# A change to a kernel

A Trainium2 kernel in raw Bass. Each change is traced through the code before it is run; then its result is given, and at the end why.

## The inputs

From the reference program:

~~~python
D_MODEL = 1024
BATCH = 1
SEQ = 1024
DEPTH = 1
N_META = 16
D_INNER = 2 * D_MODEL
D_ATTN = D_INNER // 4
D_CONV = D_INNER // 4
D_SSM = D_INNER // 2
ATTN_HEADS = 4
ATTN_QK_DIM = D_ATTN // (2 * ATTN_HEADS)
ATTN_V_DIM = 2 * ATTN_QK_DIM
SCONV_WIDTH = 3
SSM_HEAD_DIM = 64
SSM_HEADS = D_SSM // SSM_HEAD_DIM
SSM_GROUPS = 4
SSM_STATE = 128
SSM_CONV_WIDTH = 4
SSM_CONV_DIM = D_SSM + 2 * SSM_GROUPS * SSM_STATE
CHUNK = 128
N_PAD = CHUNK - N_META
NORM_EPS = 1e-5
MASK_VALUE = -1e30
IN_SPLIT_SIZES = (D_ATTN, D_ATTN, D_ATTN, D_ATTN,
                  D_CONV, D_CONV, D_CONV, D_CONV,
                  D_SSM, SSM_CONV_DIM, SSM_HEADS)
N_IN = sum(IN_SPLIT_SIZES)
IN_SPLIT_POINTS = tuple(int(s) for s in np.cumsum(IN_SPLIT_SIZES)[:-1])
kernel_name = "hybrid_diffattn_shortconv_ssd_meta"
_drawn_inputs = setup_inputs
def setup_inputs(seed: int = 0) -> dict:
    key = jax.random.key(seed)
    ks = jax.random.split(key, 16)
    nrm = jax.random.normal
    dt0 = jnp.exp(jax.random.uniform(ks[11], (DEPTH, SSM_HEADS), minval=math.log(1e-3), maxval=math.log(1e-1)))
    return {
        "x": nrm(ks[0], (BATCH, SEQ, D_MODEL), jnp.float32),
        "meta_tokens": nrm(ks[1], (N_META, D_MODEL), jnp.float32),
        "norm_w": 1.0 + 0.02 * nrm(ks[2], (DEPTH, D_MODEL), jnp.float32),
        "w_in": nrm(ks[3], (DEPTH, D_MODEL, N_IN), jnp.float32) * D_MODEL ** -0.5,
        "w_out": nrm(ks[4], (DEPTH, D_INNER, D_MODEL), jnp.float32) * D_INNER ** -0.5,
        "attn_lambda": 0.1 * nrm(ks[5], (DEPTH, 4, ATTN_QK_DIM), jnp.float32),
        "attn_norm_w": 1.0 + 0.02 * nrm(ks[6], (DEPTH, ATTN_V_DIM), jnp.float32),
        "sconv_w": nrm(ks[7], (DEPTH, SCONV_WIDTH, D_CONV), jnp.float32) * SCONV_WIDTH ** -0.5,
        "ssm_conv_w": nrm(ks[8], (DEPTH, SSM_CONV_WIDTH, SSM_CONV_DIM), jnp.float32) * SSM_CONV_WIDTH ** -0.5,
        "ssm_conv_b": 0.02 * nrm(ks[9], (DEPTH, SSM_CONV_DIM), jnp.float32),
        "ssm_a_log": jnp.log(jax.random.uniform(ks[10], (DEPTH, SSM_HEADS), minval=1.0, maxval=16.0)),
        "ssm_dt_bias": dt0 + jnp.log(-jnp.expm1(-dt0)),
        "ssm_d": 1.0 + 0.02 * nrm(ks[12], (DEPTH, SSM_HEADS), jnp.float32),
        "ssm_norm_w": 1.0 + 0.02 * nrm(ks[13], (DEPTH, D_SSM), jnp.float32),
        "final_norm_w": 1.0 + 0.02 * nrm(ks[14], (D_MODEL,), jnp.float32),
    }
def setup_inputs(seed=0):
    import zlib
    import numpy as np
    out = dict(_drawn_inputs(seed))
    spreads = {}
    factors = {'norm_w': 2.699,
     'attn_lambda': 23.9,
     'attn_norm_w': 64.0,
     'ssm_conv_b': 29.152,
     'ssm_d': 64.0,
     'ssm_norm_w': 39.976,
     'final_norm_w': 8.251}
    for name, (base, spread) in spreads.items():
        noise = np.random.default_rng([zlib.crc32(name.encode()), seed]).standard_normal(out[name].shape)
        drawn = base * np.exp(spread * noise) if base else spread * noise
        out[name] = __import__('jax').numpy.asarray(drawn.astype(out[name].dtype))
    for name, factor in factors.items():
        out[name] = (out[name] * factor).astype(out[name].dtype)
    return out
~~~

## The kernel

This version passes the check below. Parts that the changes do not touch are left out, as marked.

~~~python
import math
from contextlib import ExitStack
import numpy as np
import concourse.bass as bass
from concourse import mybir
F32 = mybir.dt.float32
F32R = mybir.dt.float32r
BF16 = mybir.dt.bfloat16
ALU = mybir.AluOpType
ACT = mybir.ActivationFunctionType
AX = mybir.AxisListType
P = 128
D = 1024
T = 1024
META = 16
L = META + T
PIECES = 3
PW = 348
LP = PIECES * PW
KD = D // P
N_IN = 7184
HEADS = 4
QK = 64
QB = T // P
CH = QB + 1
SH = 16
R = SH // HEADS
HD = 64
GW = R * HD
OB = 4
XT = D // P
KO = 2 * D // P
HALF = D // 2
EPS = 1e-5
LAM_INIT = 0.8 - 0.6 * math.exp(-0.3 * 0)
MASK = -1e30
O_TOP = 2.0 ** 64
C_Q, C_K, C_V, C_G, C_CB, C_CC, C_CH, C_GC = (512 * n for n in range(8))
C_Z, C_XS, C_B, C_C, C_DT = 4096, 5120, 6144, 6656, 7168
TILES = [(C_Q, P), (C_K, P), (C_V, P), (C_G, P), (C_XS, GW), (C_XS + P, GW), (C_B, P), (C_C, P),
         (C_Z, GW), (C_Z + P, GW), (C_CB, P), (C_CC, P), (C_CH, P), (C_GC, P)]
NT = len(TILES)
(TQ, TK, TV, TG, TXS0, TXS1, TB, TC, TZ0, TZ1, TCB, TCC, TCH, TGC) = range(NT)
PZ = TZ0 * PIECES
PPI = (NT - 2) * PIECES + QB
def first_piece(t):
    return t * PIECES if t <= TZ0 else PZ + QB + (t - TCB) * PIECES
def tile_of(p):
    return divmod(p, PIECES) if p < PZ else (TCB + (p - PZ - QB) // PIECES, (p - PZ - QB) % PIECES)
R_CW, R_CB, R_SW, R_SN, R_NW, R_AN, R_END = 0, 64, 80, 92, 100, 108, 109
def schedule(last):
    out = []
    def add(name, arg=0, d=0):
        if not (last and d):
            out.append((name, arg, d))
    def ahead(name, t, d):
        add(name, t % NT, d + t // NT)
    def half_pieces(tiles, d):
        units = []
        for t in tiles:
            for tc in range(PIECES):
                for h in range(2):
                    p = first_piece(t) + tc
                    u = []
                    if (tc, h) == (0, 0):
                        u += [("load", t + 2, d), ("split", t + 1, d)]
                        if t == TXS0:
                            u.append(("params", 0, d))
                    u.append(("project", (p, h), d))
                    if h == 1:
                        u.append(("piece", p, d))
                        if tc == PIECES - 1 and TXS0 <= t <= TC:
                            u.append(("taps", t, d))
                    if (tc, h) == (1, 0) and TXS0 < t <= TC:
                        u.append(("gate_taps", t - 1, d))
                    units.append(u)
        return units
    def filler(units, slots):
        state = [0, 0.0]
        def fill(weight=1.0):
            state[1] += weight
            while state[0] < len(units) and state[0] < len(units) * state[1] / slots - 1e-9:
                for name, arg, d in units[state[0]]:
                    if name in ("load", "split"):
                        ahead(name, arg, d)
                    else:
                        add(name, arg, d)
                state[0] += 1
        return fill
    fill = filler(half_pieces([TG, TXS0, TXS1, TB, TC], 0), sum(ATT_FILL))
    for s in range(QB + 1):
        f = ATT_FILL[s] / 3
        if s < QB:
            add("scores", (s, 0))
        if s == 0:
            add("turn_v")
        fill(f)
        if s >= 2:
            add("attn_out", s - 2)
        if s >= 1:
            add("turn", s - 1)
        if s < QB:
            add("exp", (s, 0))
        fill(f)
        if s < QB:
            add("scores", (s, 1))
            add("exp", (s, 1))
        if s >= 1 and s < QB:
            add("values", s - 1)
        if s < QB:
            add("mix", s)
        fill(f)
    add("gate_taps", TC)
    add("split", TZ1)
    add("load", TCB)
    add("load", TCC)
    add("z", 1)
    add("values", QB - 1)
    add("decay", 1)
    add("chunk", 0)
    add("z", 2)
    add("attn_out", QB - 1)
    add("store_attn")
    units = [[("z", a, 0)] for a in range(3, QB + 1)]
    units[-1].append(("split", TCB, 0))
    conv = half_pieces([TCB, TCC, TCH, TGC], 0)
    conv[-1].append(("conv", 0, 0))
    if last:
        for n in range(len(conv)):
            if ("split", TGC, 0) in conv[n]:
                conv[n].append(("out_load", 0, 0))
        conv[-1] += [("out_split", n, 0) for n in range(OB)]
        units += conv
    else:
        units += conv + half_pieces([TQ, TK, TV], 1)
    slots = LAST_FILL if last else SCAN_FILL
    fill = filler(units, sum(slots))
    for c in range(1, CH + 3):
        f = slots[c - 1] / 3
        if c < CH:
            add("chunk", c)
# ... lines 142 to 144 left out
        if c - 1 < CH:
            add("scan", c - 1)
            if 0 < c < CH - 1:
                add("carry", c)
        if c + 1 < CH:
            add("decay", c + 1)
        fill(f)
        if 1 <= c - 2 < CH:
            add("ssm_out", c - 2)
        fill(f)
    add("store_ssm")
    return out
ATT_FILL = (2, 2, 2, 2, 2, 2, 2, 2, 2)
SCAN_FILL = (1,) * 10 + (0,)
LAST_FILL = (1,) * 9 + (0, 0)
BODY = schedule(False)
LAST = schedule(True)
AHEAD = [("load", 0, 1), ("load", 1, 1), ("split", 0, 1)] + [s for s in BODY if s[2] == 1 and s[:2] not in (("load", 0), ("load", 1), ("split", 0))]
DVE_OWN = 82
class Chain:
    def __init__(self, sem, per):
        self.sem, self.per, self.base, self.n, self.before = sem, per, 0, 0, None
    def begin(self, i):
        if self.before is None:
            self.before = self.n
        self.base, self.n = self.before + i * self.per, 0
    def end(self):
        assert self.n == self.per, self.n
    def __call__(self, eng, ins):
        self.n += 1
        ins.then_inc(self.sem, 1)
        eng.wait_ge(self.sem, self.base + self.n)
def token_cols(c):
    return (0, META) if c == 0 else (META + P * (c - 1), META + P * c)
def build(nc, x, meta_tokens, norm_w, w_in, w_out, attn_lambda, attn_norm_w, sconv_w, ssm_conv_w,
# ... lines 180 to 184 left out
    with ExitStack() as ctx:
        def sb(name, shape, dt=F32):
            return ctx.enter_context(nc.sbuf_tensor(name, shape, dt))
        def sem(name):
            return ctx.enter_context(nc.semaphore(name))
# ... lines 190 to 197 left out
        def part(n):
            taken[0] += n
            return work[:, taken[0] - n:taken[0]]
# ... lines 201 to 216 left out
        y_hi = u_hi[:, :, :].rearrange("p k n -> p (k n)")[:, 0:OB * T].rearrange("p (b n) -> p b n", b=OB)
        y_lo = u_lo[:, :, :].rearrange("p k n -> p (k n)")[:, 0:OB * T].rearrange("p (b n) -> p b n", b=OB)
        wo_raw = w_raw[:, :, :, :].rearrange("p b k n -> p (b k n)").rearrange("p (b n) -> p b n", b=OB)
        wo_hi = w_hi[:, :, :, :].rearrange("p b k n -> p (b k n)").rearrange("p (b n) -> p b n", b=OB)
        wo_lo = w_lo[:, :, :, :].rearrange("p b k n -> p (b k n)").rearrange("p (b n) -> p b n", b=OB)
# ... lines 222 to 225 left out
        conv_b_s = sb("conv_b_s", [P, LP])
        conv_u = sb("conv_u", [P, 2 + LP])
        conv_g = sb("conv_g", [P, LP])
        conv_y = sb("conv_y", [P, T])
# ... lines 230 to 239 left out
        state = sb("state", [P, GW])
# ... lines 241 to 257 left out
        par_cw = sb("par_cw", [P, 4, 4])
        par_cb = sb("par_cb", [P, 4])
        par_cbh = sb("par_cbh", [P, 4])
        par_sw = sb("par_sw", [P, 3])
# ... lines 262 to 275 left out
        def few(n):
            used[0] += n
            return small[:, used[0] - n:used[0]]
# ... lines 279 to 297 left out
        ps = ctx.enter_context(nc.psum_tensor("ps", [P, 8, 512], F32))
# ... lines 299 to 344 left out
        bank_free = [sem("bank_free0"), sem("bank_free1")]
# ... lines 346 to 351 left out
        raw_free = sem("raw_free")
# ... lines 353 to 361 left out
        a_tr = sem("a_tr")
        a_t_ok = sem("a_t_ok")
        a_m_ok = sem("a_m_ok")
# ... lines 365 to 369 left out
        o_n_ok = sem("o_n_ok")
        o_tr = sem("o_tr")
        attn_ok = sem("attn_ok")
        attn_st = sem("attn_st")
        convg_ok = sem("convg_ok")
        convg_st = sem("convg_st")
# ... lines 376 to 380 left out
        x_free = sem("x_free")
# ... lines 382 to 397 left out
        y_lo_ok = sem("y_lo_ok")
        wo_lo_ok = sem("wo_lo_ok")
        out_k = sem("out_k")
        x_res = sem("x_res")
        out_bank = sem("out_bank")
        h_ok = sem("h_ok")
# ... lines 404 to 418 left out
        def _(eng):
            def load_x(r):
                if r >= 2:
                    eng.wait_ge(x_tr, r - 1)
                if r == 0:
                    eng.dma_start(prob[0][0:META, 0:D], meta_tokens).then_inc(x_in[0], 16)
                else:
                    eng.dma_start(prob[r % 2][:, 0:D], x_rows[(r - 1) * P:r * P, :]).then_inc(x_in[r % 2], 16)
# ... lines 427 to 449 left out
            x_tiles = x_rows.rearrange("(t p) d -> p t d", p=P)
            def load_out(half, k, b):
                eng.dma_start(y_raw[:, b, :], y_dram[bass.ds(k * P, P), :]).then_inc(yw_in[b], 16)
                eng.dma_start(wo_raw[:, b, :], w_out_rows[bass.ds(k * P, P), half * HALF:(half + 1) * HALF]).then_inc(yw_in[b], 16)
            def iteration(i, steps):
                for step, a, d in steps:
                    it = i + d
                    if step == "load":
                        at, by = TILES[a]
                        eng.wait_ge(w_lo_ok, it * NT + a + 1)
                        eng.dma_start(w_raw[:, a % 2, :, :], w_in_t[:, :, bass.ds(it * by + at, P)]).then_inc(w_in_ok[a % 2], 16)
                    elif step == "store_attn":
                        eng.wait_ge(attn_ok, it * QB + QB + 1)
                        eng.dma_start(y_dram[bass.ds(it * P, P), :], gate[:, META:L]).then_inc(attn_st, 16)
                    elif step == "conv":
                        eng.wait_ge(convg_ok, it + 2)
                        eng.dma_start(y_dram[bass.ds(it * P + HEADS * P, P), :], conv_y[:, :]).then_inc(convg_st, 16)
                    elif step == "decay":
                        eng.wait_ge(seg_ok, it * QB + max(a - 2, 0) + 1)
                        eng.dma_start(acum_b[:, a % 2, :, :],
                                      acum_dram[bass.ds(it * R, R), a * P:(a + 1) * P].partition_broadcast(P)).then_inc(acum_in[a % 2], 16)
                    elif step == "store_ssm":
                        eng.wait_ge(ys_ok, it * QB + QB + 1)
                        for t in range(2):
                            eng.dma_start(y_dram[bass.ds(it * GW + (2 * HEADS + t) * P, P), :], ys[:, t, :]).then_inc(ssm_st, 16)
                    elif step == "out_load":
                        eng.wait_ge(attn_st, 16 * HEADS + 16)
                        eng.wait_ge(s_done, HEADS * 2 * QB + 1)
                        eng.wait_ge(v_tr, HEADS + 1)
                        eng.wait_ge(w_lo_ok, HEADS * NT + 2)
                        for b in range(OB):
                            load_out(0, b, b)
# ... lines 482 to 484 left out
            iteration(HEADS - 1, LAST)
            def load_group(half, g):
                for b in range(OB):
                    n = half * KO + OB * g + b
                    eng.wait_ge(y_lo_ok, n - OB + 2)
                    eng.wait_ge(wo_lo_ok, n - OB + 2)
                    load_out(half, OB * g + b, b)
            eng.wait_ge(convg_st, 16 * HEADS + 16)
            eng.wait_ge(ssm_st, 32 * HEADS + 16)
            eng.wait_ge(scan_done, HEADS * CH + 1)
            eng.wait_ge(g_ok, HEADS * QB + 1)
            eng.dma_start(w_fin, final_norm_w.partition_broadcast(P)).then_inc(x_res, 16)
            with eng.Fori(1, KO // OB) as g:
# ... lines 498 to 508 left out
        def _(eng):
# ... lines 510 to 523 left out
            eng.memset(m_half[:, :], -0.5).then_inc(consts, 1)
            eng.memset(u_hi[:, :, L:LP].bitcast(F32), 0.0).then_inc(consts, 1)
            eng.memset(u_lo[:, :, L:LP].bitcast(F32), 0.0).then_inc(consts, 1)
            eng.wait_ge(consts, 8)
            def power(n, to, of, rows_=P):
                return eng.tensor_tensor(to[0:rows_, n:n + 1], of[0:rows_, n:n + 1], m_half[0:rows_, :], ALU.pow)
            def x_power(r):
                eng.wait_ge(x_ms, r + 1)
                power(r % 2, rs, ms, META if r == 0 else P).then_inc(x_rs, 1)
            x_power(0)
            for r in range(CH):
# ... lines 535 to 538 left out
                eng.wait_ge(u_hi_ok, r + 1)
                eng.tensor_tensor(u_lo[:, :, a:b], src, u_hi[:, :, a:b].bitcast(F32), ALU.subtract).then_inc(u_lo_ok, 1)
            eng.wait_ge(w_hi_ok, 1)
            eng.tensor_tensor(wd_lo, wd_raw, wd_hi.bitcast(F32), ALU.subtract).then_inc(w_lo_ok, 1)
            def low_w(n, b):
                eng.wait_ge(yw_hi, n + 1)
                eng.tensor_tensor(wo_lo[:, b, :], wo_raw[:, b, :], wo_hi[:, b, :].bitcast(F32), ALU.subtract).then_inc(wo_lo_ok, 1)
            def iteration(i, steps):
                for step, a, d in steps:
                    it = i + d
                    if step == "split":
                        eng.wait_ge(w_hi_ok, it * NT + a + 2)
                        eng.tensor_tensor(w_lo[:, a % 2, :, :], w_raw[:, a % 2, :, :],
                                          w_hi[:, a % 2, :, :].bitcast(F32), ALU.subtract).then_inc(w_lo_ok, 1)
                    elif step == "attn_out":
                        eng.wait_ge(o_ms_ok, it * QB + a + 2)
                        power(0, o_rs, o_ms).then_inc(o_rs_ok, 1)
                    elif step == "chunk" and a < CH - 1:
                        n = META if a == 0 else P
                        eng.wait_ge(xdt_ok, it * CH + a + 1)
                        eng.wait_ge(scan_done, it * CH + max(a - 1, 0) + 1)
                        eng.tensor_tensor(xdd[0:n, a % 2, :].rearrange("p (r d) -> p r d", r=R),
                                          xdt[0:n, a % 2, :].rearrange("p (r d) -> p r d", r=R),
                                          sg[0:n, 2, a, :].unsqueeze(2).to_broadcast([n, R, HD]), ALU.mult).then_inc(xdd_ok, 1)
                    elif step == "carry":
                        eng.wait_ge(state_ok, it * (CH - 1) + a + 1)
                        eng.tensor_tensor(state_d[:, :].rearrange("p (r d) -> p r d", r=R),
                                          state[:, :].rearrange("p (r d) -> p r d", r=R),
                                          sg[:, 4, a, :].unsqueeze(2).to_broadcast([P, R, HD]), ALU.mult).then_inc(sd_ok, 1)
                    elif step == "norm":
                        eng.wait_ge(z_ms_ok, it * QB + a + 1)
                        power(a % 2, z_rs, z_ms).then_inc(z_rs_ok, 1)
                    elif step == "out_split":
                        low_w(a, a)
# ... lines 573 to 584 left out
            def x_square(r):
                n = META if r == 0 else P
                eng.wait_ge(x_in[r % 2], 16 * (r // 2 + 1))
                eng.wait_ge(x_ms, max(r - 1, 0))
                eng.wait_ge(x_sq, r)
                eng.activation(th_tile[0:n, 0:D], prob[r % 2][0:n, 0:D], ACT.Square,
                               accum_out=ss[0:n, r % 2:r % 2 + 1]).then_inc(x_sq, 1)
# ... lines 592 to 612 left out
            def high(n, b):
                eng.wait_ge(yw_in[b], (n - b) * (32 // OB) + 32)
                eng.copy(y_hi[:, b, :], y_raw[:, b, :])
                eng.copy(wo_hi[:, b, :], wo_raw[:, b, :]).then_inc(yw_hi, 1)
# ... lines 617 to 741 left out
        def _(eng):
# ... lines 743 to 757 left out
            def x_mean(r):
                n = META if r == 0 else P
                eng.wait_ge(x_sq, r + 1)
                eng.tensor_scalar(ms[0:n, r % 2:r % 2 + 1], ss[0:n, r % 2:r % 2 + 1], 1.0 / D, EPS, ALU.mult, ALU.add).then_inc(x_ms, 1)
            def x_scale(r):
                n = META if r == 0 else P
                eng.wait_ge(x_rs, r + 1)
                eng.tensor_scalar(prob[r % 2][0:n, 0:D], prob[r % 2][0:n, 0:D], rs[0:n, r % 2:r % 2 + 1], None, ALU.mult).then_inc(x_n, 1)
# ... lines 766 to 824 left out
            def low_y(n, b):
                eng.wait_ge(yw_hi, n + 1)
                eng.tensor_tensor(y_lo[:, b, :], y_raw[:, b, :], y_hi[:, b, :].bitcast(F32), ALU.subtract).then_inc(y_lo_ok, 1)
            def iteration(i, steps):
                for step, a, d in steps:
# ... lines 830 to 847 left out
                    elif step == "piece":
# ... lines 849 to 852 left out
                        if t == TK:
                            eng.wait_ge(piece_done, it * PPI + a + 2)
                            eng.wait_ge(s_done, it * 2 * QB + 1)
                            eng.tensor_copy(k_t[:, cols], src).then_inc(done, 1)
                        elif t == TG:
                            eng.wait_ge(attn_st, it * 16 + 16)
                            eng.wait_ge(th_ok, it * 6 + tc + 1)
                            eng.scalar_tensor_tensor(gate[:, cols], th_piece[:, a % 2, :], 1.0, src, ALU.add, ALU.mult).then_inc(done, 1)
                        elif t == TCH:
                            eng.wait_ge(piece_done, it * PPI + a + 2)
                            eng.wait_ge(bank_free[(a - PIECES) % 2], it * (PPI // 2) + (a - PIECES) // 2 + 2)
                            c2 = slice(2 + tc * PW, 2 + (tc + 1) * PW)
                            eng.tensor_tensor(conv_u[:, c2], src, conv_u[:, c2], ALU.mult).then_inc(done, 1)
                        elif t == TGC:
                            eng.wait_ge(th_ok, it * 6 + 3 + tc + 1)
                            eng.scalar_tensor_tensor(conv_g[:, cols], th_piece[:, a % 2, :], 1.0, src, ALU.add, ALU.mult).then_inc(done, 1)
                    elif step == "taps":
                        n = a - TXS0
                        dst = (xs[:, 0, :], xs[:, 1, :], b_t, c_t)[n]
                        src = raws[n % 2]
                        for b in range(2):
                            eng.wait_ge(bank_free[b], it * (PPI // 2) + (PIECES * (a + 1) + 1 - b) // 2 + 1)
                        own(eng, eng.tensor_scalar(dst, src[:, 0:LP], par_cw[:, 0, n:n + 1], par_cb[:, n:n + 1], ALU.mult, ALU.add))
                        for j in range(1, 4):
                            ins = eng.scalar_tensor_tensor(dst, src[:, j:j + LP], par_cw[:, j, n:n + 1], dst, ALU.mult, ALU.add)
                            if j < 3:
                                own(eng, ins)
                        ins.then_inc(raw_free, 1)
                    elif step == "gate_taps":
                        n = a - TXS0
                        dst = (xs[:, 0, :], xs[:, 1, :], b_t, c_t)[n]
                        eng.wait_ge(thc_ok, it * 4 + n + 1)
                        eng.scalar_tensor_tensor(dst, th_tile[:, :], 1.0, dst, ALU.add, ALU.mult).then_inc(conv_ok, 1)
                    elif step == "turn_v":
                        eng.wait_ge(v_tr, it + 2)
                        eng.tensor_copy(v_blk[:, 0:4, :], t_ps[0][:, :]).then_inc(v_blk_ok, 1)
                    elif step == "scores":
# ... lines 890 to 893 left out
                        if s > 0:
                            eng.wait_ge(exp_ok, n - 1 + 1)
                        eng.tensor_reduce(mx[:, m:m + 1], s_ps[:, 0:nk], AX.X, ALU.max, negate=True).then_inc(max_ok, 1)
                    elif step == "mix":
                        nk = P * (a + 1) + META
# ... lines 899 to 907 left out
                        eng.tensor_copy(a_t[:, 0:nb, :], t_ps[0][:, 0:nb * P]).then_inc(a_t_ok, 1)
                    elif step == "values":
                        b = a % 2
                        eng.wait_ge(o_done, it * QB + a + 1)
                        own(eng, eng.tensor_scalar(o_n, o_ps[:, P:2 * P], rinv[:, b, 0:1], O_TOP, ALU.mult, ALU.min))
                        eng.tensor_scalar(o_n, o_n, -O_TOP, O_TOP ** -0.5, ALU.max, ALU.mult).then_inc(o_c_ok, 1)
                    elif step == "attn_out":
                        n = it * QB + a
                        b = a % 2
                        eng.wait_ge(o_sq, n + 2)
                        own(eng, eng.tensor_scalar(o_fit[:, :], o_ss[:, :], O_TOP, None, ALU.is_lt))
                        eng.tensor_scalar(o_ms[:, :], o_ss[:, :], 1.0 / P, EPS / O_TOP, ALU.mult, ALU.add).then_inc(o_ms_ok, 1)
                        eng.wait_ge(o_rs_ok, n + 1)
                        eng.tensor_scalar(o_n, o_n, o_rs[:, 0:1], o_fit[:, 0:1], ALU.mult, ALU.mult).then_inc(o_n_ok, 1)
                        eng.wait_ge(o_tr, n + 1)
                        ca, cb = token_cols(a + 1)
                        eng.scalar_tensor_tensor(gate[:, ca:cb], o_ps[:, 2 * P:3 * P], a_norm[:, 0:1], gate[:, ca:cb],
                                                 ALU.mult, ALU.mult).then_inc(attn_ok, 1)
                    elif step == "conv":
                        eng.wait_ge(convg_st, it * 16 + 16)
                        own(eng, eng.tensor_scalar(conv_y[:, :], conv_u[:, META:META + T], par_sw[:, 0:1], None, ALU.mult))
                        for j in range(1, 3):
                            own(eng, eng.scalar_tensor_tensor(conv_y[:, :], conv_u[:, META + j:META + j + T], par_sw[:, j:j + 1],
                                                              conv_y[:, :], ALU.mult, ALU.add))
                        own(eng, eng.tensor_tensor(conv_y[:, :], conv_y[:, :], conv_b_s[:, META:L], ALU.mult))
                        eng.scalar_tensor_tensor(conv_y[:, :], conv_y[:, :], 0.5, conv_g[:, META:L], ALU.mult, ALU.mult).then_inc(convg_ok, 1)
                    elif step == "decay":
                        eng.wait_ge(acum_in[a % 2], it * 64 + 16 * ((a + 1) // 2))
                        eng.wait_ge(scan_done, it * CH + max(a - 1, 0) + 1)
                        for r in range(R):
                            ins = eng.tensor_scalar(lmat[:, a % 2, r, :], acum_b[:, a % 2, r, :], sg[:, 1, a, r:r + 1], 0.0,
                                                    ALU.subtract, ALU.min)
                        ins.then_inc(seg_ok, 1)
                    elif step == "chunk":
# ... lines 942 to 949 left out
                        if a > 0:
                            eng.tensor_tensor(xd[:, b, :].rearrange("p (r d) -> p r d", r=R), x3,
                                              dg[:, :].unsqueeze(2).to_broadcast([P, R, HD]), ALU.mult)
                            own(eng, eng.scalar_tensor_tensor(cbm[:, b, :], x_ps[b][:, 3 * P:4 * P], 0.25, tri[:, :], ALU.mult, ALU.mult))
                        eng.tensor_copy(b_n[0:n, b, :], x_ps[b][0:n, 2 * P:3 * P]).then_inc(x_free, 1)
                        if a > 0:
                            eng.wait_ge(l_ok, it * QB + a)
# ... lines 957 to 959 left out
                    elif step == "z":
# ... lines 961 to 964 left out
                        eng.scalar_tensor_tensor(z_n[:, a - 1, :], th_piece[:, p % 2, 0:GW], 1.0, pb[p % 2][:, 0:GW],
                                                 ALU.add, ALU.mult).then_inc(bank_free[p % 2], 1)
                    elif step == "scan":
                        b = a % 2
                        eng.wait_ge(scan_done, it * CH + a + 2)
                        if a == 0:
                            eng.tensor_copy(state[:, :], st_ps[:, 0:GW]).then_inc(state_ok, 1)
                        elif a < CH - 1:
                            eng.wait_ge(sd_ok, it * (CH - 2) + a)
# ... lines 974 to 997 left out
            def add_bank(half, t):
                eng.wait_ge(out_bank, half * QB + t + 1)
                h = h_res[:, t, half * HALF:(half + 1) * HALF]
                eng.tensor_tensor(h, ps[:, t, :], h, ALU.add).then_inc(h_ok, 1)
# ... lines 1002 to 1018 left out
            def finish(t):
                eng.wait_ge(f_rs_ok, t + 1)
                eng.scalar_tensor_tensor(h_res[:, t, HALF:D], h_res[:, t, HALF:D], f_rs[:, t:t + 1], w_fin[:, HALF:D], ALU.mult, ALU.mult).then_inc(f_ok, 1)
# ... lines 1022 to 1028 left out
        def _(eng):
            def turn(dst, src, n=P):
                return eng.transpose(dst, src, ident[0:n, 0:n])
# ... lines 1032 to 1042 left out
            eng.wait_ge(lam_row, 1)
            eng.matmul(o_ps[:, 0:1], ones[0:1, :], lam_s[0:1, 5:6], start=True, stop=True).then_inc(lam_pe, 1)
            def project(dst, m, cols, wh, wl, ks=range(KD)):
                terms = [(wh, u_hi), (wh, u_lo), (wl, u_hi)]
                for k in ks:
                    for n, (w, u) in enumerate(terms):
                        ins = eng.matmul(dst, w[:, k, 0:m], u[:, k, cols], start=(k == 0 and n == 0), stop=(k == KD - 1 and n == 2))
                return ins
            eng.wait_ge(u_lo_ok, CH)
            eng.wait_ge(w_lo_ok, 1 + 1)
            for tc in range(PIECES):
                if tc == 2:
                    eng.wait_ge(lam_ok, 1)
                project(ps[0:SH, 5 + tc, 0:PW], SH, slice(tc * PW, (tc + 1) * PW), wd_hi, wd_lo).then_inc(dt_pe, 1)
            eng.wait_ge(dt_row_ok, 1)
            for c in range(CH):
# ... lines 1059 to 1061 left out
            eng.matmul(o_ps[:, 0:CH * SH], tri[:, :], sp[:, 4, :], start=True, stop=True)
            eng.matmul(o_ps[:, CH * SH:2 * CH * SH], ones[:, :], sp[:, 4, :], start=True, stop=True).then_inc(cum_pe, 1)
            eng.wait_ge(acum_ok, 1)
            eng.wait_ge(stat_x, 1)
            for c in range(CH):
                ins = turn(ps[0:SH, 5 + c // 4, (c % 4) * P:(c % 4 + 1) * P], stat[:, 1, c, :])
            ins.then_inc(acum_tr, 1)
            eng.wait_ge(acum_row, 1)
            def iteration(i, steps):
                for step, a, d in steps:
                    it = i + d
                    if step == "project":
                        p, h = a
                        t, tc = tile_of(p)
                        if (tc, h) == (0, 0):
                            eng.wait_ge(w_lo_ok, it * NT + t + 3)
                        if h == 0:
                            eng.wait_ge(bank_free[p % 2], it * (PPI // 2) + p // 2 + 1)
                        ins = project(pb[p % 2][:, 0:PW], P, slice(tc * PW, (tc + 1) * PW), w_hi[:, t % 2], w_lo[:, t % 2],
                                      range(h * KD // 2, (h + 1) * KD // 2))
                        if h == 1:
                            ins.then_inc(piece_done, 1)
                    elif step == "turn_v":
                        for b in range(2):
                            eng.wait_ge(bank_free[b], it * (PPI // 2) + (PIECES * (TV + 1) + 1 - b) // 2 + 1)
                        eng.wait_ge(ys_ok, it * QB + 1)
                        eng.wait_ge(state_ok, it * (CH - 1) + 1)
# ... lines 1089 to 1092 left out
                    elif step == "scores":
                        s, m = a
                        n = it * 2 * QB + 2 * s + m
                        if (s, m) == (0, 0):
                            for b in range(2):
                                eng.wait_ge(bank_free[b], it * (PPI // 2) + PIECES * (TK + 1) // 2 + 1)
                            eng.wait_ge(x_free, it * CH + 1)
                            eng.wait_ge(y_gated, it * QB + 1)
                        eng.wait_ge(exp_ok, n + 1)
                        qa, qb = token_cols(s + 1)
                        q = q_map[m][:, qa:qb]
                        for at in range(0, (s + 1) * P, 512):
# ... lines 1105 to 1107 left out
                            if last:
                                eng.matmul(s_ps[:, s * P:(s + 1) * P], ident_b[:, :], mask_b[:, :], start=False, stop=True)
                        eng.matmul(s_ps[:, (s + 1) * P:(s + 1) * P + META], q, k_t[:, 0:META], start=True, stop=True).then_inc(s_done, 1)
                    elif step == "turn":
                        eng.wait_ge(mix_ok, it * QB + a + 2)
                        if a == 0:
                            eng.wait_ge(v_meta_ok, it + 1)
                            eng.wait_ge(v_blk_ok, it + 1)
                        eng.wait_ge(a_t_ok, it * QB + a + 1)
                        eng.wait_ge(a_m_ok, it * QB + a + 1)
                        eng.wait_ge(attn_ok, it * QB + a + 1)
                        for n in range(a + 1):
                            turn(t_ps[n // 4][:, (n % 4) * P:(n % 4 + 1) * P], prob[0][:, n * P:(n + 1) * P])
                        turn(o_ps[0:META, 0:P], prob[0][:, (a + 1) * P:(a + 1) * P + META]).then_inc(a_tr, 1)
                    elif step == "values":
                        eng.wait_ge(a_t_ok, it * QB + a + 2)
                        eng.wait_ge(a_m_ok, it * QB + a + 2)
                        for n in range(a + 1):
                            eng.matmul(o_ps[:, P:2 * P], a_t[:, n, :], v_blk[:, n, :], start=(n == 0), stop=False)
                        eng.matmul(o_ps[:, P:2 * P], a_meta[:, :], v_meta, start=False, stop=True).then_inc(o_done, 1)
                    elif step == "attn_out":
                        eng.wait_ge(o_n_ok, it * QB + a + 1)
                        turn(o_ps[:, 2 * P:3 * P], o_n).then_inc(o_tr, 1)
                    elif step == "chunk":
                        n = META if a == 0 else P
# ... lines 1133 to 1137 left out
                        if a >= 2:
                            eng.wait_ge(x_free, it * CH + a - 1 + 1)
                        for t in range(2):
                            turn(x_ps[b][0:n, t * P:(t + 1) * P], xs[:, t, ca:cb])
# ... lines 1142 to 1145 left out
                    elif step == "z":
                        p = PZ + a - 1
                        ca, cb = token_cols(a)
                        if a == 1:
                            eng.wait_ge(w_lo_ok, it * NT + TZ1 + 2 + 1)
                        eng.wait_ge(bank_free[p % 2], it * (PPI // 2) + p // 2 + 1)
                        terms = [(u_hi, w_hi), (u_hi, w_lo), (u_lo, w_hi)]
                        for k in range(KD):
# ... lines 1154 to 1156 left out
                    elif step == "scan":
# ... lines 1158 to 1160 left out
                        if a == 0:
                            eng.wait_ge(attn_ok, it * QB + QB + 1)
                        if a > 0:
                            eng.wait_ge(y_gated, it * QB + max(a - 2, 0) + 1)
# ... lines 1165 to 1168 left out
                            ins = eng.matmul(y_ps[b][:, GW:2 * GW], c_t[:, ca:cb], state[:, :], start=True, stop=True)
                        if a < CH - 1:
                            eng.wait_ge(xdd_ok, it * (CH - 1) + a + 2)
                            eng.wait_ge(x_free, it * CH + a + 2)
                            ins = eng.matmul(st_ps[:, 0:GW], b_n[0:n, b, :], xdd[0:n, b, :], start=True, stop=True)
                        ins.then_inc(scan_done, 1)
                    elif step == "ssm_out":
                        eng.wait_ge(y_n_ok, it * QB + a)
                        eng.wait_ge(ys_ok, it * QB + a - 1 + 1)
                        turn(yt_ps[:, 0:P], y_n[:, a % 2, 0:P])
                        turn(yt_ps[:, P:2 * P], y_n[:, a % 2, P:2 * P]).then_inc(y_tr, 1)
            iteration(-1, AHEAD)
            with eng.Fori(0, HEADS - 1) as i:
                iteration(i, BODY)
            iteration(HEADS - 1, LAST)
            def multiply(n, b, t, first, last):
                terms = [(y_hi, wo_hi), (y_hi, wo_lo), (y_lo, wo_hi)]
                for m, (y, w) in enumerate(terms):
                    ins = eng.matmul(ps[:, t, :], y[:, b, t * P:(t + 1) * P], w[:, b, :], start=(first and m == 0),
                                     stop=(last and m == 2), skip_group_check=True)
                return ins
            def out_tile(n, b, half, first):
                eng.wait_ge(y_lo_ok, n + 2)
                eng.wait_ge(wo_lo_ok, n + 2)
                for t in range(QB):
                    if first and half == 1:
                        eng.wait_ge(h_ok, t + 1)
                    ins = multiply(n, b, t, first, False)
                ins.then_inc(out_k, 1)
            for b in range(2):
                eng.wait_ge(bank_free[b], HEADS * PPI // 2 + 1)
            eng.wait_ge(y_gated, HEADS * QB + 1)
            eng.wait_ge(ys_ok, HEADS * QB + 1)
            for half in range(2):
                for b in range(OB):
                    out_tile(half * KO + b, b, half, b == 0)
                with eng.Fori(1, KO // OB - 1) as g:
                    for b in range(OB):
                        out_tile(half * KO + OB * g + b, b, half, False)
                at = (half + 1) * KO - OB
                for b in range(OB - 2):
                    out_tile(at + b, b, half, False)
                eng.wait_ge(y_lo_ok, at + OB + 1)
                eng.wait_ge(wo_lo_ok, at + OB + 1)
                for t in range(QB):
                    for b in range(OB - 2, OB):
                        ins = multiply(at + b, b, t, False, b == OB - 1)
                    ins.then_inc(out_bank, 1)
_INS = ["x", "meta_tokens", "norm_w", "w_in", "w_out", "attn_lambda", "attn_norm_w", "sconv_w", "ssm_conv_w",
        "ssm_conv_b", "ssm_a_log", "ssm_dt_bias", "ssm_d", "ssm_norm_w", "final_norm_w"]
def kernel(**inputs):
# ... lines 1220 to 1223 left out
    for name in _INS:
        a = np.ascontiguousarray(inputs[name])
        arrays[f"in_{name}"] = a
        args.append(nc.dram_tensor(f"in_{name}", a.shape, mybir.dt.from_np(a.dtype), kind="ExternalInput").ap())
    args.append(nc.dram_tensor("out_0", (1, T, D), F32, kind="ExternalOutput").ap())
    args.append(nc.dram_tensor("y_scratch", (2 * D, T), F32, kind="Internal").ap())
    args.append(nc.dram_tensor("acum_scratch", (SH, CH * P), F32, kind="Internal").ap())
# ... lines 1231 to 1234 left out
~~~

## The check

Each version is built for the chip and then run in the instruction-level simulator with its race detector on. The run must end, and the outputs must be finite and agree with the reference within bounds. A version can fail by a data race, a semaphore race, a deadlock, NaN or inf, wrong values, a read of memory that it has not written, or a refusal by the build. The simulator fills memory that was never written with NaN and refuses most reads of bytes that still belong to an earlier tile.

## Change 1, to the kernel above

~~~diff
--- before.py
+++ after.py
@@ -56,38 +56,44 @@
     def ahead(name, t, d):
         add(name, t % NT, d + t // NT)
     def half_pieces(tiles, d):
-        units = []
+        units = [[] for _ in range(len(tiles) * PIECES * 2)]
+        tail = [[] for _ in range(6)]
+        places = units + tail
+        n = 0
         for t in tiles:
+            units[n] += [("load", t + 2, d), ("split", t + 1, d)]
+            if t == TXS0:
+                units[n].append(("params", 0, d))
             for tc in range(PIECES):
-                for h in range(2):
-                    p = first_piece(t) + tc
-                    u = []
-                    if (tc, h) == (0, 0):
-                        u += [("load", t + 2, d), ("split", t + 1, d)]
-                        if t == TXS0:
-                            u.append(("params", 0, d))
-                    u.append(("project", (p, h), d))
-                    if h == 1:
-                        u.append(("piece", p, d))
-                        if tc == PIECES - 1 and TXS0 <= t <= TC:
-                            u.append(("taps", t, d))
-                    if (tc, h) == (1, 0) and TXS0 < t <= TC:
-                        u.append(("gate_taps", t - 1, d))
-                    units.append(u)
-        return units
+                p = first_piece(t) + tc
+                units[n].append(("project", (p, 0), d))
+                units[n + 1] += [("project", (p, 1), d), ("piece", p, d)]
+                n += 2
+            if TXS0 <= t <= TC:
+                for tap in range(4):
+                    places[n - 1 + tap].append(("taps", (t, tap), d))
+                places[n + 3].append(("gate_taps", t, d))
+            if t == TGC:
+                for part in range(5):
+                    places[n - 1 + part].append(("conv", part, d))
+        return units, tail
     def filler(units, slots):
         state = [0, 0.0]
         def fill(weight=1.0):
             state[1] += weight
             while state[0] < len(units) and state[0] < len(units) * state[1] / slots - 1e-9:
-                for name, arg, d in units[state[0]]:
-                    if name in ("load", "split"):
-                        ahead(name, arg, d)
-                    else:
-                        add(name, arg, d)
+                emit(units[state[0]])
                 state[0] += 1
         return fill
-    fill = filler(half_pieces([TG, TXS0, TXS1, TB, TC], 0), sum(ATT_FILL))
+    def emit(unit):
+        for name, arg, d in unit:
+            if name in ("load", "split"):
+                ahead(name, arg, d)
+            else:
+                add(name, arg, d)
+    units, tail = half_pieces([TG, TXS0, TXS1, TB, TC], 0)
+    units[-1] += [("split", TZ1, 0), ("load", TCB, 0), ("load", TCC, 0)]
+    fill = filler(units, sum(ATT_FILL))
     for s in range(QB + 1):
         f = ATT_FILL[s] / 3
         if s < QB:
@@ -95,44 +101,49 @@
         if s == 0:
             add("turn_v")
         fill(f)
-        if s >= 2:
-            add("attn_out", s - 2)
         if s >= 1:
             add("turn", s - 1)
         if s < QB:
             add("exp", (s, 0))
+        if s >= 2:
+            add("attn_out", s - 2)
+        if s == QB:
+            emit(tail[0])
+            emit(tail[1])
+            add("z", 1)
         fill(f)
         if s < QB:
             add("scores", (s, 1))
             add("exp", (s, 1))
-        if s >= 1 and s < QB:
+        if s >= 1:
             add("values", s - 1)
         if s < QB:
             add("mix", s)
+        if s >= 1:
+            add("o_norm", s - 1)
         fill(f)
-    add("gate_taps", TC)
-    add("split", TZ1)
-    add("load", TCB)
-    add("load", TCC)
-    add("z", 1)
-    add("values", QB - 1)
-    add("decay", 1)
+    add("z", 2)
+    emit(tail[2])
     add("chunk", 0)
-    add("z", 2)
+    add("z", 3)
+    emit(tail[3])
     add("attn_out", QB - 1)
     add("store_attn")
-    units = [[("z", a, 0)] for a in range(3, QB + 1)]
+    add("decay", 1)
+    units = [[("z", a, 0)] for a in range(4, QB + 1)]
     units[-1].append(("split", TCB, 0))
-    conv = half_pieces([TCB, TCC, TCH, TGC], 0)
-    conv[-1].append(("conv", 0, 0))
+    conv, tail = half_pieces([TCB, TCC, TCH, TGC], 0)
     if last:
         for n in range(len(conv)):
             if ("split", TGC, 0) in conv[n]:
                 conv[n].append(("out_load", 0, 0))
-        conv[-1] += [("out_split", n, 0) for n in range(OB)]
         units += conv
     else:
-        units += conv + half_pieces([TQ, TK, TV], 1)
+        more = half_pieces([TQ, TK, TV], 1)[0]
+        for n, unit in enumerate(tail):
+            more[n] += unit
+        tail = []
+        units += conv + more
     slots = LAST_FILL if last else SCAN_FILL
     fill = filler(units, sum(slots))
     for c in range(1, CH + 3):
@@ -148,13 +159,22 @@
                 add("carry", c)
         if c + 1 < CH:
             add("decay", c + 1)
+        if c == CH and last:
+            for unit in tail:
+                emit(unit)
+            add("out_split", 0)
+            add("out_split", 1)
+            add("out_begin")
         fill(f)
         if 1 <= c - 2 < CH:
             add("ssm_out", c - 2)
         fill(f)
     add("store_ssm")
+    if last:
+        add("out_split", 2)
+        add("out_split", 3)
     return out
-ATT_FILL = (2, 2, 2, 2, 2, 2, 2, 2, 2)
+ATT_FILL = (2, 2, 2, 2, 2, 2, 2, 2, 0)
 SCAN_FILL = (1,) * 10 + (0,)
 LAST_FILL = (1,) * 9 + (0, 0)
 BODY = schedule(False)
@@ -461,7 +481,7 @@
                     elif step == "store_attn":
                         eng.wait_ge(attn_ok, it * QB + QB + 1)
                         eng.dma_start(y_dram[bass.ds(it * P, P), :], gate[:, META:L]).then_inc(attn_st, 16)
-                    elif step == "conv":
+                    elif step == "conv" and a == 4:
                         eng.wait_ge(convg_ok, it + 2)
                         eng.dma_start(y_dram[bass.ds(it * P + HEADS * P, P), :], conv_y[:, :]).then_inc(convg_st, 16)
                     elif step == "decay":
@@ -550,7 +570,7 @@
                         eng.wait_ge(w_hi_ok, it * NT + a + 2)
                         eng.tensor_tensor(w_lo[:, a % 2, :, :], w_raw[:, a % 2, :, :],
                                           w_hi[:, a % 2, :, :].bitcast(F32), ALU.subtract).then_inc(w_lo_ok, 1)
-                    elif step == "attn_out":
+                    elif step == "o_norm":
                         eng.wait_ge(o_ms_ok, it * QB + a + 2)
                         power(0, o_rs, o_ms).then_inc(o_rs_ok, 1)
                     elif step == "chunk" and a < CH - 1:
@@ -867,17 +887,20 @@
                             eng.wait_ge(th_ok, it * 6 + 3 + tc + 1)
                             eng.scalar_tensor_tensor(conv_g[:, cols], th_piece[:, a % 2, :], 1.0, src, ALU.add, ALU.mult).then_inc(done, 1)
                     elif step == "taps":
-                        n = a - TXS0
+                        t, j = a
+                        n = t - TXS0
                         dst = (xs[:, 0, :], xs[:, 1, :], b_t, c_t)[n]
                         src = raws[n % 2]
-                        for b in range(2):
-                            eng.wait_ge(bank_free[b], it * (PPI // 2) + (PIECES * (a + 1) + 1 - b) // 2 + 1)
-                        own(eng, eng.tensor_scalar(dst, src[:, 0:LP], par_cw[:, 0, n:n + 1], par_cb[:, n:n + 1], ALU.mult, ALU.add))
-                        for j in range(1, 4):
+                        if j == 0:
+                            for b in range(2):
+                                eng.wait_ge(bank_free[b], it * (PPI // 2) + (PIECES * (t + 1) + 1 - b) // 2 + 1)
+                            own(eng, eng.tensor_scalar(dst, src[:, 0:LP], par_cw[:, 0, n:n + 1], par_cb[:, n:n + 1], ALU.mult, ALU.add))
+                        else:
                             ins = eng.scalar_tensor_tensor(dst, src[:, j:j + LP], par_cw[:, j, n:n + 1], dst, ALU.mult, ALU.add)
                             if j < 3:
                                 own(eng, ins)
-                        ins.then_inc(raw_free, 1)
+                            else:
+                                ins.then_inc(raw_free, 1)
                     elif step == "gate_taps":
                         n = a - TXS0
                         dst = (xs[:, 0, :], xs[:, 1, :], b_t, c_t)[n]
@@ -911,26 +934,29 @@
                         eng.wait_ge(o_done, it * QB + a + 1)
                         own(eng, eng.tensor_scalar(o_n, o_ps[:, P:2 * P], rinv[:, b, 0:1], O_TOP, ALU.mult, ALU.min))
                         eng.tensor_scalar(o_n, o_n, -O_TOP, O_TOP ** -0.5, ALU.max, ALU.mult).then_inc(o_c_ok, 1)
-                    elif step == "attn_out":
+                    elif step == "o_norm":
                         n = it * QB + a
-                        b = a % 2
                         eng.wait_ge(o_sq, n + 2)
                         own(eng, eng.tensor_scalar(o_fit[:, :], o_ss[:, :], O_TOP, None, ALU.is_lt))
                         eng.tensor_scalar(o_ms[:, :], o_ss[:, :], 1.0 / P, EPS / O_TOP, ALU.mult, ALU.add).then_inc(o_ms_ok, 1)
                         eng.wait_ge(o_rs_ok, n + 1)
                         eng.tensor_scalar(o_n, o_n, o_rs[:, 0:1], o_fit[:, 0:1], ALU.mult, ALU.mult).then_inc(o_n_ok, 1)
-                        eng.wait_ge(o_tr, n + 1)
+                    elif step == "attn_out":
+                        eng.wait_ge(o_tr, it * QB + a + 1)
                         ca, cb = token_cols(a + 1)
                         eng.scalar_tensor_tensor(gate[:, ca:cb], o_ps[:, 2 * P:3 * P], a_norm[:, 0:1], gate[:, ca:cb],
                                                  ALU.mult, ALU.mult).then_inc(attn_ok, 1)
                     elif step == "conv":
-                        eng.wait_ge(convg_st, it * 16 + 16)
-                        own(eng, eng.tensor_scalar(conv_y[:, :], conv_u[:, META:META + T], par_sw[:, 0:1], None, ALU.mult))
-                        for j in range(1, 3):
-                            own(eng, eng.scalar_tensor_tensor(conv_y[:, :], conv_u[:, META + j:META + j + T], par_sw[:, j:j + 1],
+                        if a == 0:
+                            eng.wait_ge(convg_st, it * 16 + 16)
+                            own(eng, eng.tensor_scalar(conv_y[:, :], conv_u[:, META:META + T], par_sw[:, 0:1], None, ALU.mult))
+                        elif a < 3:
+                            own(eng, eng.scalar_tensor_tensor(conv_y[:, :], conv_u[:, META + a:META + a + T], par_sw[:, a:a + 1],
                                                               conv_y[:, :], ALU.mult, ALU.add))
-                        own(eng, eng.tensor_tensor(conv_y[:, :], conv_y[:, :], conv_b_s[:, META:L], ALU.mult))
-                        eng.scalar_tensor_tensor(conv_y[:, :], conv_y[:, :], 0.5, conv_g[:, META:L], ALU.mult, ALU.mult).then_inc(convg_ok, 1)
+                        elif a == 3:
+                            own(eng, eng.tensor_tensor(conv_y[:, :], conv_y[:, :], conv_b_s[:, META:L], ALU.mult))
+                        else:
+                            eng.scalar_tensor_tensor(conv_y[:, :], conv_y[:, :], 0.5, conv_g[:, META:L], ALU.mult, ALU.mult).then_inc(convg_ok, 1)
                     elif step == "decay":
                         eng.wait_ge(acum_in[a % 2], it * 64 + 16 * ((a + 1) // 2))
                         eng.wait_ge(scan_done, it * CH + max(a - 1, 0) + 1)
@@ -1067,6 +1093,21 @@
                 ins = turn(ps[0:SH, 5 + c // 4, (c % 4) * P:(c % 4 + 1) * P], stat[:, 1, c, :])
             ins.then_inc(acum_tr, 1)
             eng.wait_ge(acum_row, 1)
+            def multiply(n, b, t, first, last):
+                terms = [(y_hi, wo_hi), (y_hi, wo_lo), (y_lo, wo_hi)]
+                for m, (y, w) in enumerate(terms):
+                    ins = eng.matmul(ps[:, t, :], y[:, b, t * P:(t + 1) * P], w[:, b, :], start=(first and m == 0),
+                                     stop=(last and m == 2), skip_group_check=True)
+                return ins
+            def out_tile(n, b, half, first, banks=range(QB)):
+                eng.wait_ge(y_lo_ok, n + 2)
+                eng.wait_ge(wo_lo_ok, n + 2)
+                for t in banks:
+                    if first and half == 1:
+                        eng.wait_ge(h_ok, t + 1)
+                    ins = multiply(n, b, t, first, False)
+                if banks[-1] == QB - 1:
+                    ins.then_inc(out_k, 1)
             def iteration(i, steps):
                 for step, a, d in steps:
                     it = i + d
@@ -1115,7 +1156,6 @@
                             eng.wait_ge(v_blk_ok, it + 1)
                         eng.wait_ge(a_t_ok, it * QB + a + 1)
                         eng.wait_ge(a_m_ok, it * QB + a + 1)
-                        eng.wait_ge(attn_ok, it * QB + a + 1)
                         for n in range(a + 1):
                             turn(t_ps[n // 4][:, (n % 4) * P:(n % 4 + 1) * P], prob[0][:, n * P:(n + 1) * P])
                         turn(o_ps[0:META, 0:P], prob[0][:, (a + 1) * P:(a + 1) * P + META]).then_inc(a_tr, 1)
@@ -1172,6 +1212,12 @@
                             eng.wait_ge(x_free, it * CH + a + 2)
                             ins = eng.matmul(st_ps[:, 0:GW], b_n[0:n, b, :], xdd[0:n, b, :], start=True, stop=True)
                         ins.then_inc(scan_done, 1)
+                    elif step == "out_begin":
+                        for b in range(2):
+                            eng.wait_ge(bank_free[b], HEADS * PPI // 2 + 1)
+                        eng.wait_ge(x_free, HEADS * CH + 1)
+                        for b in range(2):
+                            out_tile(b, b, 0, b == 0, range(QB // 2))
                     elif step == "ssm_out":
                         eng.wait_ge(y_n_ok, it * QB + a)
                         eng.wait_ge(ys_ok, it * QB + a - 1 + 1)
@@ -1181,27 +1227,11 @@
             with eng.Fori(0, HEADS - 1) as i:
                 iteration(i, BODY)
             iteration(HEADS - 1, LAST)
-            def multiply(n, b, t, first, last):
-                terms = [(y_hi, wo_hi), (y_hi, wo_lo), (y_lo, wo_hi)]
-                for m, (y, w) in enumerate(terms):
-                    ins = eng.matmul(ps[:, t, :], y[:, b, t * P:(t + 1) * P], w[:, b, :], start=(first and m == 0),
-                                     stop=(last and m == 2), skip_group_check=True)
-                return ins
-            def out_tile(n, b, half, first):
-                eng.wait_ge(y_lo_ok, n + 2)
-                eng.wait_ge(wo_lo_ok, n + 2)
-                for t in range(QB):
-                    if first and half == 1:
-                        eng.wait_ge(h_ok, t + 1)
-                    ins = multiply(n, b, t, first, False)
-                ins.then_inc(out_k, 1)
-            for b in range(2):
-                eng.wait_ge(bank_free[b], HEADS * PPI // 2 + 1)
             eng.wait_ge(y_gated, HEADS * QB + 1)
             eng.wait_ge(ys_ok, HEADS * QB + 1)
             for half in range(2):
                 for b in range(OB):
-                    out_tile(half * KO + b, b, half, b == 0)
+                    out_tile(half * KO + b, b, half, b == 0, range(QB // 2 if half == 0 and b < 2 else 0, QB))
                 with eng.Fori(1, KO // OB - 1) as g:
                     for b in range(OB):
                         out_tile(half * KO + OB * g + b, b, half, False)
~~~

### Trace

1. The diff, in order.
- `half_pieces`: unit lists are prebuilt. Taps, gate taps and conv parts are spread over `places = units + tail`, and it now returns `units, tail`.
- `filler`/`emit`: the same emission, factored out.
- Attention phase: `attn_out` of s-2 moves behind `turn` of s-1, `o_norm` is split off, and at s=8 tail units and `z` 1 are emitted. `ATT_FILL` ends in 0.
- Scan phase: `tail` goes into the next head's units, or in LAST is emitted at `c == CH`, followed by `out_split` 0 and 1 and `out_begin`.
- SP: the conv store happens only at part 4.
- Pool: `power(0, ...)` moves to `o_norm`.
- DVE: `taps` by tap, `o_norm`/`attn_out` split, `conv` in five parts.
- PE: `multiply`/`out_tile` move up with `banks`, `turn` loses its `attn_ok` wait, `out_begin` is new, and the `bank_free` waits move into it.

2. Own-increment counts. Before, DVE had three chained steps per tap tile (first, j=1, j=2) and four in conv. After: j==0, 1, 2 chain and j==3 gives `raw_free`; conv parts 0 to 3 chain and part 4 gives `convg_ok`. `o_norm` keeps its one chained step. The per-head total is unchanged, so `assert self.n == self.per` holds. Each chained step still waits for itself before the next DVE instruction, so spreading them opens no read-after-write hole.

3. Taps against their raw buffer. For TXS0 (n after the tile = 12), taps fall in places 11 to 14 and the gate in 15. Tap 3 at 14 releases `raws[0]`. TXS1 fills the other parity. TB's first `piece` is in unit 19, after the taps. Its evacuating lines are partly left out, but this spacing gives no reversal.

4. Attention fill. `sum(ATT_FILL)` is 16, and s=0..7 make 24 calls of 2/3, so x=16 at the end of s=7 and all 30 units are out. The tail at s=8 follows the last unit. TC taps: tap 0 in unit 29, taps 1 to 3 in tail[0..2], gate in tail[3]. `chunk` 0 is added after tail[2], before tail[3]. Does chunk 0 need the gated C tile? The printed chunk steps transpose `xs` and fill `b_n`; the remaining lines are left out. For a=0 no C product is shown, and `scan` 0 comes later.

5. Removed `attn_ok` in `turn`. `turn(s-1)` waits for `mix_ok` at `it*QB+a+2`, that is, mix(s-1). The DVE order in round s-1 is attn_out(s-3), values(s-2), mix(s-1). If mix's left-out line signals from DVE, both earlier readers of `o_ps` are done. That direction is closed.

6. The other direction. In round s=2 PE runs turn(1), whose last write is `o_ps[0:META, 0:P]`, then immediately attn_out(0), which waits only for `o_n_ok` and writes `o_ps[:, 2*P:3*P]`. The copy to `a_meta` (line left out) reads `o_ps[0:META, 0:P]` after `a_tr`. `o_n_ok` comes from `o_norm(0)`, queued in round 1, so it does not follow that copy. The bytes are disjoint, but 3*P = 384 fp32 columns suggest one 512-column bank. The Trainium skill's PSUM page says two engines on one bank and quadrant collide whatever the address. This is a possible B: whether a collision is reported depends on overlap and on bank granularity. Similarly, values(1) on PE waits for `a_t_ok` and `a_m_ok`, while DVE's attn_out(0) read sits behind the `a_t` copy.

7. LAST scan phase, counting units. `z` 4..8 gives 5 and conv tiles 4*3*2 = 24, so `len(units)` = 29. `LAST_FILL` is nine ones and two zeros, slots = 9. Per c, f = 1/3 and two `fill(f)` are printed; the third falls in lines 142 to 144 if `/ 3` means three calls.
- c=1: after the first fill x=0.333, 29*0.333/9 = 1.07, so 2 units are out.
- c=5: after three fills x=5, 16.1, 17 units.
- c=8: after three fills x=8, 25.8, 26 units.
- c=9, at `if c == CH and last`: x=8.333, 29*8.333/9 = 26.85, 27 units.
Units 27 and 28 are still to come.

8. What are they? Conv units 22 and 23 are the last piece of TGC: `project (p,0)`, then `project (p,1)`, `piece p` and `conv` part 0. p = first_piece(TGC)+2 = 36+8... `PZ` = TZ0*3 = 24, so first_piece(13) = 24+8+9 = 41 and p = 43. The tail with conv parts 1 to 4, then `out_split` 0, 1 and `out_begin`, are all placed before them. The conv parts by themselves would be computed out of order: part 0 would overwrite `conv_y` after the store was triggered.

9. Does `out_begin` depend on p=43? PE runs `eng.wait_ge(bank_free[b], HEADS * PPI // 2 + 1)`. PPI = 12*3+8 = 44, so the threshold is 89. The base is 1: project p=0 at it=0 waits for 1, and `turn_v` b=0 waits for (9+1)//2+1 = 6 after pieces 0, 2, 4, 6, 8. Each head frees each bank 22 times, so 89 needs all 88. The last for bank 1 is p=43 of head 3 (43 % 2 = 1, 43//2 = 21, the 22nd). Its `piece` on DVE needs PE's `project (43, ...)`, which PE queues after `out_begin`. PE executes in program order, so `bank_free[1]` stops at 88 and PE waits for ever.

10. Could the left-out lines rescue it? With no hidden fill x=8 and 26 units are out, worse. Only two or more hidden fills per c would exhaust the units earlier, against the `/ 3`. The old code met these waits after `iteration(HEADS - 1, LAST)`, when the third fill of c=9 had brought x to 9.

11. Remaining places. `out_split` 0, which writes `u_hi` through `y_hi`, is also queued before the `project` steps of p=43; its ACT waits are left out. `out_tile` for banks 4..7 still increments `out_k` once per tile. In BODY the tail is merged into 6 of the 18 later units, in order, which is sound.

12. Weighing. The stall in step 9 lies on every schedule, given three fills per c. The shared-bank access of step 6 comes earlier in time but needs bank-level detection or overlap. The forecast is a deadlock in the last head, PE standing at `out_begin`.

Verdict before the run: it deadlocks (chance of passing: 9 in 100).

### Result

The version failed with a data race.

~~~text
PsumBankConflict: PSUM bank conflict (core 0): Activation READ(ps) and the earlier PE WRITE(ps) both use PSUM bank 7, partitions 0-31, and nothing orders them: the earlier instruction is PE instruction #522 and engine Activation is only synchronized with PE instructions through #521.
Prior Instruction I-4677 :  PE Matmult wait:S[o_n_ok]>=R[PE_tmp_4475] out=[dt.float32@ps_set+3840:[[4096, 128], [1, 128]]] in=[dt.float32@ident_set:[[128, 128], [1, 128]], dt.float32@y_a_set+128:[[256, 128], [1, 128]]] start_tensor_calc=True stop_tensor_calc=True is_transpose=True tile_size=(128, 128) tile_position=(0, 0)  update:S[o_tr]++1
Current Instruction I-1165 : ACT TensorCopy wait:S[a_tr]>=R[Activation_tmp_1162] out=[dt.float32@a_meta_set:[[128, 16], [1, 128]]] in=[dt.float32@ps_set+3584:[[4096, 16], [1, 128]]]  update:S[a_m_ok]++1
~~~

## Trying a fix

Step 6 found it: PE #522 writes `o_ps` columns 256 to 383 in bank 7 while Activation, synchronized through #521, still reads for `a_meta`. `attn_out` needs `a_m_ok`; `values` needs `attn_ok` (step 6, end). Steps 8 and 9 show `out_begin` one round early; it must follow the units.

~~~diff
--- before.py
+++ after.py
@@ -160,5 +160,5 @@
         if c + 1 < CH:
             add("decay", c + 1)
-        if c == CH and last:
+        if c == CH + 1 and last:
             for unit in tail:
                 emit(unit)
@@ -1163,8 +1163,10 @@
                         eng.wait_ge(a_t_ok, it * QB + a + 2)
                         eng.wait_ge(a_m_ok, it * QB + a + 2)
+                        eng.wait_ge(attn_ok, it * QB + a + 1)
                         for n in range(a + 1):
                             eng.matmul(o_ps[:, P:2 * P], a_t[:, n, :], v_blk[:, n, :], start=(n == 0), stop=False)
                         eng.matmul(o_ps[:, P:2 * P], a_meta[:, :], v_meta, start=False, stop=True).then_inc(o_done, 1)
                     elif step == "attn_out":
+                        eng.wait_ge(a_m_ok, it * QB + min(a + 1, QB - 1) + 2)
                         eng.wait_ge(o_n_ok, it * QB + a + 1)
                         turn(o_ps[:, 2 * P:3 * P], o_n).then_inc(o_tr, 1)
~~~

PE's `attn_out` now follows the copy of the latest `turn`, and `values` follows the previous `attn_ok`; both signals come from earlier steps. The `min` keeps the last block from waiting for a copy that never comes. At c=10 all 29 units are out, so `bank_free` can reach 89. The remaining risk is left-out waits: `chunk` 0 now precedes the last gate, and may deadlock if it counts all four `conv_ok`. Chance of passing: 57 in 100.

The patched version deadlocked.

~~~text
DeadlockException: Deadlock detected!
simulate(): machine quiescent with 6 timeline(s) still parked — deadlock:
  Core 0: PE waits for DVE, DVE waits for PE.
  The program has branches, so an instruction said to be still to come may never run.
  Core 0: PE is stuck at I-5246 (RegisterAlu, just before kernel.py:1057): conv_ok (Sem149) is 4 and must be >= 5. DVE I-2559 (TensorScalarPtr, kernel.py:908) adds 1 on each pass of its loop, and DVE is stuck in that loop at I-2806; 7 more instructions would add to it.
  Core 0: DVE is stuck at I-2806 (EventSemaphore, just before kernel.py:974): x_done (Sem175) is 0 and must be >= 1. PE I-5250 (Matmult, kernel.py:1057) would add 1, but comes 3 instructions after I-5246, where PE is stuck; 17 more instructions would add to it.
[cut]
~~~

### A second try, on top of the first

The run shows no bank conflict any more. Another fault that the first one hid now stands. PE is parked in a matmul step with `conv_ok` at 4, needing 5. DVE is parked with `x_done` at 0, needing the PE matmult three instructions later. The message is cut. If the semaphore starts at 1 like its fellows, 4 means three of the four `gate_taps` increments, and 5 asks for the gate of `TC`. The wait is likely `chunk` 0's, in left-out lines. The change places that gate in `tail[3]` and adds `chunk` 0 before `emit(tail[3])`; the old schedule had `add("gate_taps", TC)` first. DVE therefore meets `chunk` 0 before the fourth increment. The repair must restore that order: moving `chunk` 0 behind `tail[3]` keeps the taps spread and the `z` steps between them.

~~~diff
--- before.py
+++ after.py
@@ -125,7 +125,7 @@
     add("z", 2)
     emit(tail[2])
-    add("chunk", 0)
     add("z", 3)
     emit(tail[3])
+    add("chunk", 0)
     add("attn_out", QB - 1)
     add("store_attn")
~~~

DVE now issues the fourth gate before it waits for `chunk` 0's transposes, so `conv_ok` reaches 5 and PE can raise `x_done`. `z` 3 only follows `z` 1 and `z` 2 through their banks, so moving it ahead of `chunk` 0 adds no cycle. What remains is unproved: the later heads, the tail merged into the next head, and the early `out_begin` with its left-out split waits have not yet been reached. Chance of passing: 66 in 100.

The patched version passed the check.

The three edits of the first try and the move of `chunk` 0 together pass the check; they were not run on a chip. No run tested `attn_ok` or `CH + 1` alone, and `CH + 1` rests on a fill inferred to stand in the left-out lines 142 to 144. The first message shows that nothing orders PE's write and Activation's read; it does not show the write falling during the read. "through their banks" is false for `z` 2: pieces 24 and 26 share bank 0, 25 uses bank 1.

## Why change 1 failed

One bank and quadrant needs an order between engines even for disjoint bytes. The Trainium skill's PSUM page says a TensorE write overlapping a ScalarE read there raises `PSUM_COLLISION` and mostly corrupts the read; a run on a chip is exposed to that whenever the two overlap. Before, PE's `attn_out` preceded the next `turn` and followed `values`, which waits for `a_m_ok`. Second rule: a producer's step must not be queued behind a step in which its own engine waits, directly or through others, for a signal that another engine has queued behind a wait that counts that producer.

The trace in hindsight. Step 6 found the exact pair, but called it possible only: "whether a collision is reported depends on overlap and on bank granularity". Step 12 then ranked it below the stall because it "needs bank-level detection or overlap". The check looks for missing order, and `.then_inc(a_tr, 1)` followed by a transpose gated only by `o_n_ok` shows that from s=2 of the first head.

Step 6's last sentence was left open. In the failing version DVE's `attn_out` read follows the `a_t_ok` copy, so PE's `values` can write bank 7 during that read. This second unordered pair was not run alone; the patched version orders it with `attn_ok`.

Step 4 asked whether `chunk` 0 needs the gated C tile and left it there. The runs of the two tries answer it for the wait, whose line is left out: PE stood with `conv_ok` at 4, needing 5, and the deadlock went when the gate was put first. They do not show whether `chunk` 0 uses the data of that tile. That stall also comes earlier than the one forecast.

The stall of steps 7 to 9 recounts correctly, given one hidden fill. Step 10 miscounts its alternative: with no hidden fill, two fills per c bring x to 16/3 after c=8, so 18 units are out, not 26 at x=8; its conclusion that this is worse stands. The stall lies in the last head, so it could not be met first. It was not run; the patched version moves `out_begin` behind the units.

To carry over. When steps that share a PSUM bank are reordered or a wait between them is dropped, list every engine's access to that bank, disjoint columns included, and require a semaphore path between each neighbouring pair on different engines that touches the same quadrant. When a producing step is moved behind another step, check first that its engine cannot block there, directly or through other engines, on a wait that counts it. An unordered pair met in an early round outranks a certain stall in a later one.
